# Start-up of the projection: first weight and activation chunks packed and split by k-tile, loads issued earlier, fewer warm-up matmuls, rotary steps re-spaced

A Trainium2 kernel in raw Bass, reviewed for correctness before it was run.

## The reference

~~~python
import jax, jax.numpy as jnp
from jax import lax
import numpy as np
D_MODEL = 2048
BATCH = 1
SEQ = 512
DEPTH = 1
CHUNK = 64
WINDOW = 128
WINDOW_CHUNKS = WINDOW // CHUNK
ROPE_THETA = 10000.0
EPS = 1e-6
Q_BLOCK = 128
MASK_VALUE = -1e30
A_HEADS = 16
A_KV_HEADS = 2
A_HEAD_DIM = 64
A_WIDTH = A_HEADS * A_HEAD_DIM
B_HEADS = 8
B_Q_LORA = 512
B_KV_LORA = 256
B_NOPE = 128
B_ROPE = 64
B_V = 128
B_WIDTH = B_HEADS * B_V
MIX_WIDTH = A_WIDTH + B_WIDTH
A_Q_COLS = A_WIDTH
A_K_COLS = A_KV_HEADS * A_HEAD_DIM
A_V_COLS = A_KV_HEADS * A_HEAD_DIM
A_G_COLS = A_WIDTH
B_CQ_COLS = B_Q_LORA
B_CKV_COLS = B_KV_LORA
B_KR_COLS = B_ROPE
B_G_COLS = B_WIDTH
IN_COLS = A_Q_COLS + A_K_COLS + A_V_COLS + A_G_COLS + B_CQ_COLS + B_CKV_COLS + B_KR_COLS + B_G_COLS
kernel_name = "hybrid_swa_sink_mla_gated_block"
def rms_norm(x, w):
    xf = x.astype(jnp.float32)
    y = xf * lax.rsqrt(jnp.mean(xf * xf, axis=-1, keepdims=True) + EPS)
    return (y * w.astype(jnp.float32)).astype(x.dtype)
def rope_tables(positions, dim):
    inv_freq = 1.0 / (ROPE_THETA ** (jnp.arange(0, dim, 2, dtype=jnp.float32) / dim))
    ang = positions.astype(jnp.float32)[:, None] * inv_freq[None, :]
    return jnp.cos(ang), jnp.sin(ang)
def apply_rope(t, cos, sin):
    half = t.shape[-1] // 2
    t1, t2 = t[..., :half], t[..., half:]
    c = cos[None, :, None, :].astype(t.dtype)
    s = sin[None, :, None, :].astype(t.dtype)
    return jnp.concatenate([t1 * c - t2 * s, t2 * c + t1 * s], axis=-1)
def split_columns(h):
    sizes = [A_Q_COLS, A_K_COLS, A_V_COLS, A_G_COLS, B_CQ_COLS, B_CKV_COLS, B_KR_COLS, B_G_COLS]
    offs = [int(o) for o in np.cumsum(sizes)[:-1]]
    return jnp.split(h, offs, axis=-1)
def swa_sink_attention(q, k, v, sinks):
    bsz, seq = q.shape[0], q.shape[1]
    n_chunks = seq // CHUNK
    groups = A_HEADS // A_KV_HEADS
    qc = q.reshape(bsz, n_chunks, CHUNK, A_KV_HEADS, groups, A_HEAD_DIM)
    def band(t):
        tc = t.reshape(bsz, n_chunks, CHUNK, A_KV_HEADS, A_HEAD_DIM)
        shifted = [jnp.pad(tc, ((0, 0), (j, 0), (0, 0), (0, 0), (0, 0)))[:, :n_chunks]
                   for j in range(WINDOW_CHUNKS - 1, -1, -1)]
        return jnp.concatenate(shifted, axis=2)
    kb, vb = band(k), band(v)
    scale = A_HEAD_DIM ** -0.5
    scores = jnp.einsum('bcqhgd,bckhd->bhgcqk', qc, kb).astype(jnp.float32) * scale
    chunk_idx = jnp.arange(n_chunks)[:, None]
    back = (WINDOW_CHUNKS - 1) - jnp.arange(WINDOW_CHUNKS * CHUNK)[None, :] // CHUNK
    valid = (chunk_idx - back) >= 0
    scores = jnp.where(valid[None, None, None, :, None, :], scores, MASK_VALUE)
    sink = jnp.broadcast_to(
        sinks.astype(jnp.float32).reshape(A_KV_HEADS, groups)[None, :, :, None, None, None],
        scores.shape[:-1] + (1,))
    probs = jax.nn.softmax(jnp.concatenate([scores, sink], axis=-1), axis=-1)[..., :-1]
    out = jnp.einsum('bhgcqk,bckhd->bcqhgd', probs.astype(v.dtype), vb)
    return out.reshape(bsz, seq, A_WIDTH)
def mla_attention(q_nope, q_rope, k_nope, k_rope, v):
    bsz, seq = q_nope.shape[0], q_nope.shape[1]
    n_blocks = seq // Q_BLOCK
    scale = (B_NOPE + B_ROPE) ** -0.5
    k_chunk = jnp.arange(seq) // CHUNK
    def to_blocks(t):
        return jnp.moveaxis(t.reshape((bsz, n_blocks, Q_BLOCK) + t.shape[2:]), 1, 0)
    def one_block(args):
        qn, qr, blk = args
        s = (jnp.einsum('bqhd,bkhd->bhqk', qn, k_nope)
             + jnp.einsum('bqhd,bkd->bhqk', qr, k_rope)).astype(jnp.float32) * scale
        q_chunk = (blk * Q_BLOCK + jnp.arange(Q_BLOCK)) // CHUNK
        allowed = k_chunk[None, :] <= q_chunk[:, None]
        s = jnp.where(allowed[None, None], s, MASK_VALUE)
        p = jax.nn.softmax(s, axis=-1)
        return jnp.einsum('bhqk,bkhd->bqhd', p.astype(v.dtype), v)
    out = lax.map(one_block, (to_blocks(q_nope), to_blocks(q_rope), jnp.arange(n_blocks)))
    out = jnp.moveaxis(out, 0, 1)
    return out.reshape(bsz, seq, B_WIDTH)
def setup_inputs(seed: int = 0) -> dict:
    key = jax.random.key(seed)
    ks = jax.random.split(key, 10)
    f32 = jnp.float32
    x = jax.random.normal(ks[0], (BATCH, SEQ, D_MODEL), f32)
    norm_in_w = 1.0 + 0.02 * jax.random.normal(ks[1], (D_MODEL,), f32)
    w_in = jax.random.normal(ks[2], (D_MODEL, IN_COLS), f32) * D_MODEL ** -0.5
    sinks_a = jax.random.normal(ks[3], (A_HEADS,), f32)
    q_a_norm_w = 1.0 + 0.02 * jax.random.normal(ks[4], (B_Q_LORA,), f32)
    w_q_b = jax.random.normal(ks[5], (B_Q_LORA, B_HEADS * (B_NOPE + B_ROPE)), f32) * B_Q_LORA ** -0.5
    kv_a_norm_w = 1.0 + 0.02 * jax.random.normal(ks[6], (B_KV_LORA,), f32)
    w_kv_b = jax.random.normal(ks[7], (B_KV_LORA, B_HEADS * (B_NOPE + B_V)), f32) * B_KV_LORA ** -0.5
    w_out = jax.random.normal(ks[8], (MIX_WIDTH, D_MODEL), f32) * MIX_WIDTH ** -0.5
    final_norm_w = 1.0 + 0.02 * jax.random.normal(ks[9], (D_MODEL,), f32)
    return {"x": x, "norm_in_w": norm_in_w, "w_in": w_in, "sinks_a": sinks_a,
            "q_a_norm_w": q_a_norm_w, "w_q_b": w_q_b, "kv_a_norm_w": kv_a_norm_w,
            "w_kv_b": w_kv_b, "w_out": w_out, "final_norm_w": final_norm_w}
def reference(x, norm_in_w, w_in, sinks_a, q_a_norm_w, w_q_b, kv_a_norm_w, w_kv_b, w_out, final_norm_w):
    bsz, seq = x.shape[0], x.shape[1]
    positions = jnp.arange(seq, dtype=jnp.int32)
    cos_a, sin_a = rope_tables(positions, A_HEAD_DIM)
    cos_b, sin_b = rope_tables(positions, B_ROPE)
    for _ in range(DEPTH):
        h = rms_norm(x, norm_in_w)
        proj = jnp.einsum('bsd,dc->bsc', h, w_in)
        a_q, a_k, a_v, a_g, b_cq, b_ckv, b_kr, b_g = split_columns(proj)
        qa = apply_rope(a_q.reshape(bsz, seq, A_HEADS, A_HEAD_DIM), cos_a, sin_a)
        ka = apply_rope(a_k.reshape(bsz, seq, A_KV_HEADS, A_HEAD_DIM), cos_a, sin_a)
        va = a_v.reshape(bsz, seq, A_KV_HEADS, A_HEAD_DIM)
        out_a = swa_sink_attention(qa, ka, va, sinks_a) * jax.nn.silu(a_g)
        qb = jnp.einsum('bsr,rc->bsc', rms_norm(b_cq, q_a_norm_w), w_q_b)
        qb = qb.reshape(bsz, seq, B_HEADS, B_NOPE + B_ROPE)
        qb_nope = qb[..., :B_NOPE]
        qb_rope = apply_rope(qb[..., B_NOPE:], cos_b, sin_b)
        kvb = jnp.einsum('bsr,rc->bsc', rms_norm(b_ckv, kv_a_norm_w), w_kv_b)
        kvb = kvb.reshape(bsz, seq, B_HEADS, B_NOPE + B_V)
        kb_nope, vb = kvb[..., :B_NOPE], kvb[..., B_NOPE:]
        kb_rope = apply_rope(b_kr[:, :, None, :], cos_b, sin_b)[:, :, 0, :]
        out_b = mla_attention(qb_nope, qb_rope, kb_nope, kb_rope, vb) * jax.nn.silu(b_g)
        mixed = jnp.concatenate([out_a, out_b], axis=-1)
        x = x + jnp.einsum('bsc,cd->bsd', mixed, w_out)
    return rms_norm(x, final_norm_w)
_drawn_inputs = setup_inputs
def setup_inputs(seed=0):
    import zlib
    import numpy as np
    out = dict(_drawn_inputs(seed))
    spreads = {}
    factors = {'norm_in_w': 8.0,
     'sinks_a': 8.0,
     'q_a_norm_w': 8.0,
     'kv_a_norm_w': 8.0,
     'final_norm_w': 2.786}
    for name, (base, spread) in spreads.items():
        noise = np.random.default_rng([zlib.crc32(name.encode()), seed]).standard_normal(out[name].shape)
        drawn = base * np.exp(spread * noise) if base else spread * noise
        out[name] = __import__('jax').numpy.asarray(drawn.astype(out[name].dtype))
    for name, factor in factors.items():
        out[name] = (out[name] * factor).astype(out[name].dtype)
    return out
~~~

## The kernel before

This version passed the check below.

Parts that the change does not touch are left out, as marked.

~~~python
from contextlib import ExitStack
import concourse.bass as bass
import numpy as np
from concourse import mybir
ALU = mybir.AluOpType
ACT = mybir.ActivationFunctionType
AX = mybir.AxisListType
F32 = mybir.dt.float32
F32R = mybir.dt.float32r
BF16 = mybir.dt.bfloat16
P = 128
D_MODEL, SEQ = 2048, 512
CHUNK = 64
EPS = 1e-6
MASK_VALUE = -1e30
A_HEADS, A_KV_HEADS, A_DIM = 16, 2, 64
B_HEADS, B_NOPE, B_ROPE, B_V = 8, 128, 64, 128
Q_LORA, KV_LORA = 512, 256
A_SCALE = A_DIM ** -0.5
B_SCALE = (B_NOPE + B_ROPE) ** -0.5
K_IN = D_MODEL // P
TOK = SEQ // P
A_TILES = A_HEADS * A_DIM // P
B_TILES = B_HEADS * B_V // P
MIX_TILES = A_TILES + B_TILES
CQ_T, CKV_T = Q_LORA // P, KV_LORA // P
CE = 1024
KV0 = 0
CQ0 = KV0 + 8
QA0 = CQ0 + 8
KR_AT = 6
QA_LAST = 13
SPLIT_A_AT = QA0 + 14
KR0 = QA0 + KR_AT
GT0 = QA0 + 16 + 2
PB0 = GT0 + 32
WO0 = PB0 + 12
CHUNKS = WO0 + 32
RAW, HL = 2, 4
XS = 4
WARM = 14
AHEAD = 3
T_CQ, T_KR, T_QA, T_GT = 4, 8, 9, 17
T_PB = T_GT + 16
PAIRS = B_HEADS // 2
PB_TILES = 7
A_QUADS, A_CHUNKS = 4, SEQ // CHUNK
AT_SCORES = [{2: 0, 5: 1, 8: 2, 11: 3}] * 4
AT_TRANSPOSE = [{5: 0, 8: 1, 11: 2, 14: 3}] * 4
AT_PV = [{7: 0, 10: 1, 13: 2, 16: 3}] * 4
Q_SPLIT_AT, GATED_AT = 13, 1
LATENT_AT, LATENT_LOW_AT = {9: 0, 10: 1, 12: 2, 13: 3}, {10: (0,), 11: (1,), 13: (2, 3)}
B_STEPS = ("S0 F S1 L F T0 S2 F T1 S3 F T2 S4 F T3 S5 F S6 F V0 T4 S7 F T5 F T6 F T7 F").split()
B_PIECES = [((4, (0, 1)),), ((4, (2, 3)),), ((5, (0, 1)),), ((5, (2, 3)),), ((0, (0, 1)),), ((6, (0, 1)),), ((6, (2, 3)),),
            ((3, (0, 1)),), ((1, (0, 1)),), ((2, (0, 1)),), ()]
CHUNK_OF_TILE = (0, 2, 2, 0, 0, 1, 1)
TILE_ORDER = (4, 5, 0, 6, 3, 1, 2)
TILE_POS = {j: n for n, j in enumerate(TILE_ORDER)}
SPLIT = {j: n for n, j in enumerate(j for j in TILE_ORDER if j != 4)}
B_SPLITS, B_OWN_SPLITS = {4: 5, 5: 0, 6: 6, 8: 3}, [{0: (1,), 1: (2,)}, {0: (1,), 1: (2,)}, {0: (1,), 1: (2,)}, {0: (1, 2)}]
B_CHUNKS = [{2: (5,), 4: (6,), 10: (7,)}, {1: (8,), 3: (9,), 10: (10,)}, {1: (11,), 3: (12,), 10: (13,)},
            {1: (14,), 4: (15,), 6: (16,), 8: (17,), 10: (18,)}]
B_ROTARY = [{3: (0,), 4: (1, 2), 5: (3,), 6: (4,), 7: (5,)}] + [{2: (0,), 3: (1,), 4: (2, 3), 5: (4,), 6: (5,)}] * 3
B_ROTARY_FIRST, B_ROTARY_SECOND, B_ROTARY_HIGH = 8, 1, (0, 1, 1, 0)
B_TAKE = (9, 7, 7, 7)
T_BANK = (6, 6, 7, 6, 6, 6, 5, 6)
M_AT = {3: 2, 5: 3, 7: 4, 9: 5, 10: 6}
OUT_PIECES = [2, 1, 1, 1, 1, 1, 2, 2, 2, 1, 2]
def build(nc, w_stream, x_t, x_nat, gains, final_w, tables, out):
    with ExitStack() as ctx:
        def sem(name):
            return ctx.enter_context(nc.semaphore(name))
        def bank(name):
            return ctx.enter_context(nc.psum_tensor(name, [P, 512], F32))
        base = (nc.sbuf_base + 31) // 32 * 32
        place = [base]
        def at(name, shape, dt, offset):
            return nc.alloc_sbuf_tensor_at(name, shape, dt, offset=offset)
# ... lines 79 to 85 left out
        KB = 1024
# ... lines 87 to 160 left out
        y = at("y", [P, TOK, D_MODEL], F32, r4)
        junk = at("junk", [P, SEQ], F32, r4 + 32 * KB)
        y_gained = at("y_gained", [P, SEQ], F32, r4 + 34 * KB)
        fin_t = at("fin_t", [P, 4], F32, region(16))
        HALF, BY_ACT = SEQ // 2, 896
        assert place[0] <= nc.sbuf_usable_end, place[0]
        xs_at = [xs[:, 0, :], xs[:, 1, :]] + [mixed[:, 2 * i:2 * i + 2, :].rearrange("p a b -> p (a b)") for i in range(2)]
        sq_at = [acc[:, :], sq[:, 0, :], sq[:, 1, :]] + [mixed[:, 2 * i:2 * i + 2, :].rearrange("p a b -> p (a b)") for i in range(2, 7)]
        B = [bank(f"bank{i}") for i in range(8)]
        def turned(w):
            u, n = w % 8, P * (w % 4 + 1)
            return B[T_BANK[u]][:, 0:n]
        w_landed = [sem(f"w_landed{i}") for i in range(RAW)]
        w_hi_ready, w_lo_ready, w_used = sem("w_hi_ready"), sem("w_lo_ready"), sem("w_used")
        x_landed = [sem(f"x_landed{i}") for i in range(XS)]
        x_first, x_hi_ready, x_lo_ready, x_squared, x_summed = sem("x_first"), sem("x_hi_ready"), sem("x_lo_ready"), sem("x_squared"), sem("x_summed")
        gains_landed, tables_landed, rot_landed = sem("gains_landed"), sem("tables_landed"), sem("rot_landed")
        fold_landed, kr_folded = sem("fold_landed"), sem("kr_folded")
        y0_landed, y_landed = sem("y0_landed"), sem("y_landed")
        consts_set = sem("consts_set")
        norm_hi, norm_sum, norm_total, norm_root, norm_recip = sem("norm_hi"), sem("norm_sum"), sem("norm_total"), sem("norm_root"), sem("norm_recip")
        proj_done, proj_evac, gate_evac = sem("proj_done"), sem("proj_evac"), sem("gate_evac")
        rotated, lat_scaled, lat_hi, lat_lo = sem("rotated"), sem("lat_scaled"), sem("lat_hi"), sem("lat_lo")
        v_turned, v_kept, squares = sem("v_turned"), sem("v_kept"), sem("squares")
        a_zeroed, a_q_hi, a_q_lo, a_kv_hi, a_kv_lo = sem("a_zeroed"), sem("a_q_hi"), sem("a_q_lo"), sem("a_kv_hi"), sem("a_kv_lo")
        a_scores, a_summed, a_max, a_shift, a_exp, a_recip, a_probs = sem("a_scores"), sem("a_summed"), sem("a_max"), sem("a_shift"), sem("a_exp"), sem("a_recip"), sem("a_probs")
        a_low = sem("a_low")
        a_turned, a_pt_hi, a_pt_lo, a_pv, a_out = sem("a_turned"), sem("a_pt_hi"), sem("a_pt_lo"), sem("a_pv"), sem("a_out")
        gate_silu, gated = sem("gate_silu"), sem("gated")
        cqs_split, b_hi, b_lo = sem("cqs_split"), sem("b_hi"), sem("b_lo")
        b_rot_evac, b_rot, b_rot_hi, b_rot_lo = sem("b_rot_evac"), sem("b_rot"), sem("b_rot_hi"), sem("b_rot_lo")
        b_mask, b_scores, b_max, b_exp, b_recip, b_probs = sem("b_mask"), sem("b_scores"), sem("b_max"), sem("b_exp"), sem("b_recip"), sem("b_probs")
        b_turned, b_pt_hi, b_pt_lo, b_pv, b_out = sem("b_turned"), sem("b_pt_hi"), sem("b_pt_lo"), sem("b_pv"), sem("b_out")
        m_hi, m_lo, m_lo_pool = sem("m_hi"), sem("m_lo"), sem("m_lo_pool")
        o_done, o_evac, o_squared, o_gained, o_sum, o_total, o_root = sem("o_done"), sem("o_evac"), sem("o_squared"), sem("o_gained"), sem("o_sum"), sem("o_total"), sem("o_root")
        o_recip, o_scaled, o_scaled_act, stored = sem("o_recip"), sem("o_scaled"), sem("o_scaled_act"), sem("stored")
        block = ctx.enter_context(nc.Block())
        @block.sync
        def _(sp):
            for j in range(8):
                if j >= RAW:
                    sp.wait_ge(w_lo_ready, j - 1)
                sp.dma_start(w_raw[:, j % RAW, :], w_stream[j, :, :]).then_inc(w_landed[j % RAW], 16)
                if j >= XS:
                    sp.wait_ge(x_lo_ready, j - XS + 1)
                    sp.wait_ge(x_squared, j - XS + 1)
                sp.dma_start(xs_at[j % XS], x_t[j, :, :]).then_inc(x_landed[j % XS], 16)
            with sp.Fori(0, (CHUNKS - 8) // RAW) as i:
                for s in range(RAW):
                    sp.wait_ge(w_lo_ready, RAW * i + (7 + s))
                    sp.dma_start(w_raw[:, s, :], w_stream[bass.ds(RAW * i + (8 + s), 1), :, :].rearrange("a p c -> (a p) c"))\
                        .then_inc(w_landed[s], 16)
            for t in range(TOK - 1):
                sp.wait_ge(o_scaled_act, t + 1)
                sp.dma_start(out[0, P * t:P * t + P, 0:CE], y[:, t, 0:CE]).then_inc(stored, 16)
                sp.wait_ge(o_scaled, t + 1)
                sp.dma_start(out[0, P * t:P * t + P, CE:], y[:, t, CE:]).then_inc(stored, 16)
            sp.wait_ge(o_scaled, TOK)
            sp.dma_start(out[0, P * 3:, 3 * SEQ:], y[:, 3, 3 * SEQ:]).then_inc(stored, 16)
            sp.wait_ge(o_scaled, TOK + 1)
            sp.dma_start(out[0, P * 3:, BY_ACT:3 * SEQ], y[:, 3, BY_ACT:3 * SEQ]).then_inc(stored, 16)
            sp.wait_ge(stored, 16 * (2 * TOK + 1))
        @block.gpsimd
        def _(pool):
            def low_part(c, s):
                pool.wait_ge(w_hi_ready, c + 1)
                pool.tensor_tensor(w_lo[:, s % HL, :], w_raw[:, s % RAW, :], w_hi[:, s % HL, :].bitcast(F32), ALU.subtract)\
                    .then_inc(w_lo_ready, 1)
            def b_tile_low(p, j):
                n, par = 6 * p + SPLIT[j], p % 2
# ... lines 231 to 235 left out
                else:
                    dst, hi = (kn_lo, kn_hi) if j in (0, 3) else (qn_lo, qn_hi)
                    dst, hi = dst[par][:, j in (3, 6), :], hi[par][:, j in (3, 6), :]
                pool.tensor_tensor(dst, src, hi.bitcast(F32), ALU.subtract).then_inc(b_lo, 1)
            def mixed_low(j):
                pool.wait_ge(m_hi, j + 1)
# ... lines 242 to 245 left out
            b_head = PB0 + AHEAD + 2
            pool.wait_ge(w_lo_ready, 8)
            with pool.Fori(8 // HL, KR0 // HL) as i:
                for s in range(HL):
# ... lines 250 to 252 left out
            for c in range(KR0, KR0 + 2):
                own = w_hi[:, c % HL, :].rearrange("p (k c) -> p k c", k=8)[:, :, 64:]
                pool.wait_ge(w_hi_ready, c + 1)
                pool.tensor_tensor(own, w_raw[:, c % RAW, :].rearrange("p (k c) -> p k c", k=8)[:, :, 64:], own.bitcast(F32), ALU.subtract)\
                    .then_inc(w_lo_ready, 1)
            assert (KR0 + 2) % HL == 0
            with pool.Fori((KR0 + 2) // HL, b_head // HL) as i:
# ... lines 260 to 284 left out
                    low_part(8 * n + (head + s), head + s)
                    if s == 4:
                        pool.wait_ge(y_landed, 16 * 4)
                        for t in range(TOK):
                            pool.wait_ge(o_squared, 4 * n + (t + 2))
                            cols = bass.ds(SEQ * n, SEQ)
                            pool.tensor_tensor(y[:, t, cols], y[:, t, cols], fw[:, cols], ALU.mult).then_inc(o_gained, 1)
        @block.scalar
        def _(act):
            def high_part(c, s):
                act.wait_ge(w_landed[s % RAW], 8 * (c - s % RAW) + 16)
                if not isinstance(c, int) or c >= HL:
                    act.wait_ge(w_used, c - (HL - 1))
                act.activation(w_hi[:, s % HL, :], w_raw[:, s % RAW, :], ACT.Copy).then_inc(w_hi_ready, 1)
            def x_high(j):
                act.wait_ge(x_landed[j % XS], 16 * (j // XS + 1))
                for h in range(2):
                    k = 2 * j + h
                    ins = act.activation(x_hi[:, k, :], xs_at[j % XS][:, SEQ * h:SEQ * h + SEQ], ACT.Copy, scale=g_in[:, k:k + 1])
                    if k == 0:
                        ins.then_inc(x_first, 1)
                ins.then_inc(x_hi_ready, 1)
            def x_square(j):
                act.activation(sq_at[j], xs_at[j % XS], ACT.Square).then_inc(x_squared, 1)
            act.dma_start(gain[:, :], gains[:, :]).then_inc(gains_landed, 16)
            act.dma_start(ident[:, :], tables[:, 0:P]).then_inc(tables_landed, 16)
            def preload(func):
                act.activation(preloaded[:, :], eps[:, :], func)
            act.wait_ge(consts_set, 1)
            preload(ACT.Copy)
            high_part(0, 0)
            act.wait_ge(gains_landed, 16)
            x_high(0)
            high_part(1, 1)
            x_high(1)
            x_square(0)
            high_part(2, 2)
            act.dma_start(cos_r[:, :], tables[:, P:P + SEQ]).then_inc(tables_landed, 16)
            act.dma_start(sin_r[:, :], tables[:, P + SEQ:P + 2 * SEQ]).then_inc(tables_landed, 16)
            act.dma_start(fold[:, :], tables[:, P + 2 * SEQ:]).then_inc(fold_landed, 16)
            def root(n, total, width):
                act.wait_ge(norm_total, n)
                act.wait_ge(consts_set, 1)
                act.activation(t2[:, :], total, ACT.Sqrt, bias=eps[:, :], scale=1.0 / width).then_inc(norm_root, 1)
            def a_split_k(t):
                act.wait_ge(a_scores, 4 * t)
                act.activation(k_parts[:, 0, CHUNK:], k_dup[:, t // 2, :], ACT.Copy).then_inc(a_kv_hi, 1)
            def a_split_v(t):
                act.wait_ge(a_pv, 4 * t + 1)
                g = t // 2
                act.activation(va[:, :, 0, :], v_f[:, :, 64 * g:64 * g + 64], ACT.Copy).then_inc(a_kv_hi, 1)
            def a_split_q(t):
                act.wait_ge(a_scores, 4 * t)
# ... lines 338 to 341 left out
            for c in range(GT0):
# ... lines 343 to 356 left out
                if c == QA0:
                    act.wait_ge(proj_evac, T_KR)
                    act.activation(sq[:, 0, :], ckv[:, :, :].rearrange("p a b -> p (a b)"), ACT.Square).then_inc(squares, 1)
                    act.activation(sq[:, 1, :], cq[:, 0:2, :].rearrange("p a b -> p (a b)"), ACT.Square).then_inc(squares, 1)
                    act.wait_ge(norm_sum, 1)
                    act.activation(acc[:, :], cq[:, 2:4, :].rearrange("p a b -> p (a b)"), ACT.Square).then_inc(squares, 1)
                if c == QA0 + 4:
                    root(2, B[4][:, :], KV_LORA)
                    act.wait_ge(norm_recip, 2)
                    root(3, B[5][:, :], Q_LORA)
                    act.wait_ge(lat_scaled, 1)
                    act.activation(ckv_hi[:, :, :], ckv[:, :, :], ACT.Copy).then_inc(lat_hi, 1)
            def a_exps(t, u):
                slot = u % 2
# ... lines 371 to 376 left out
            def a_pt_high(t, u):
                act.wait_ge(a_turned, A_QUADS * t + u + 3)
                act.wait_ge(a_pv, A_QUADS * t + u + 1)
                act.activation(pta_hi[:, :], B[6][:, :], ACT.Copy).then_inc(a_pt_hi, 1)
            def a_low_halves(t, i):
                act.wait_ge(a_pv, A_QUADS * t + i + 2)
                by_head = B[7][:, :].rearrange("p (c m e q) -> p e m c q", c=2, m=2, e=2)
                act.activation(o_low[0:64, :, :, :], by_head[64:128, 0], ACT.Copy)
                act.activation(o_low[64:128, :, :, :], by_head[0:64, 1], ACT.Copy).then_inc(a_low, 1)
            for t in range(4):
                for hf in range(17):
# ... lines 388 to 401 left out
                    if hf in LATENT_AT and t == 3:
                        act.wait_ge(w_used, GT0 + 28)
                        k = LATENT_AT[hf]
                        act.activation(cqs_hi[:, k, :], cq[:, k, :], ACT.Copy).then_inc(cqs_split, 1)
                    if hf == 12 and t == 3:
                        act.wait_ge(w_used, GT0 + 30)
                        act.dma_start(cos_b[0][:, :], tables[:, P:P + SEQ]).then_inc(rot_landed, 16)
                        act.dma_start(sin_b[0][:, :], tables[:, P + SEQ:P + 2 * SEQ]).then_inc(rot_landed, 16)
                if t == 1:
                    a_split_v(2)
# ... lines 412 to 415 left out
            def b_rotary_high(p, h):
                own = slice(64 * h, 64 * h + 64)
                act.wait_ge(b_rot, p + 1)
                act.activation(qr[p % 2][own, h, :], t3[own, :], ACT.Copy, scale=B_SCALE).then_inc(b_rot_hi, 1)
            def b_tile_high(p, j):
                idx, n = PB_TILES * p + TILE_POS[j], 6 * p + SPLIT[j]
# ... lines 422 to 429 left out
                else:
                    dst, src = {0: kn_hi, 3: kn_hi, 5: qn_hi, 6: qn_hi}[j][par][:, {0: 0, 3: 1, 5: 0, 6: 1}[j], :], bk[:, :]
                act.activation(dst, src, ACT.Copy, scale=scale).then_inc(b_hi, 1)
            def b_expo(w):
                u = w % 8
# ... lines 435 to 438 left out
            def b_pt_high(w):
# ... lines 440 to 443 left out
                act.activation(ptb_hi[:, 0:i + 1, P * i:P * i + P], turned(w).rearrange("p (a b) -> p a b", a=i + 1),
                               ACT.Copy).then_inc(b_pt_hi, 1)
            def mixed_high(j):
                if j == 0:
# ... lines 448 to 456 left out
                if j >= 4:
                    act.wait_ge(b_out, 2 * (j - 4) + 3)
                act.activation(mx_hi[j][:, :, :], mixed[:, 2 * j:2 * j + 2, :], ACT.Copy).then_inc(m_hi, 1)
            act.wait_ge(w_used, PB0)
            b_tile_high(0, 5)
            b_rotary_high(0, 0)
# ... lines 463 to 469 left out
            for p in range(PAIRS):
                f = 0
                for step in B_STEPS:
# ... lines 473 to 479 left out
                    elif step[0] == "F":
                        if p == 0 and f == 2:
                            act.wait_ge(gated, 8)
                            act.dma_start(cos_b[1][:, :], tables[:, P:P + SEQ]).then_inc(rot_landed, 16)
                            act.dma_start(sin_b[1][:, :], tables[:, P + SEQ:P + 2 * SEQ]).then_inc(rot_landed, 16)
                        for j in B_OWN_SPLITS[p].get(f, ()):
                            b_tile_high(p, j)
# ... lines 487 to 506 left out
            def out_squares(n):
                for t in range(TOK):
                    act.wait_ge(o_evac, 4 * n + (t + 5))
                    act.wait_ge(o_squared, 4 * n + (t + 1))
                    act.activation(junk[:, :], y[:, t, bass.ds(SEQ * n, SEQ)], ACT.Square, accum_out=sumsq[:, t, bass.ds(n, 1)]).then_inc(o_squared, 1)
            act.sem_inc(o_squared, 1)
            for s in range(4, 8):
# ... lines 514 to 523 left out
            for t in range(TOK - 1):
                act.wait_ge(o_evac, 12 + t + 5)
                act.wait_ge(o_squared, 12 + t + 1)
                act.activation(junk[:, :], y[:, t, 3 * SEQ:], ACT.Square, accum_out=sumsq[:, t, 3:4]).then_inc(o_squared, 1)
                act.wait_ge(o_sum, t + 1)
                act.activation(fin[:, t, 1:2], fin[:, t, 0:1], ACT.Sqrt, bias=eps[:, :], scale=1.0 / D_MODEL).then_inc(o_root, 1)
                act.wait_ge(o_recip, t + 1)
                act.wait_ge(o_gained, 8 + t + 1)
                act.activation(y[:, t, 0:CE], y[:, t, 0:CE], ACT.Copy, scale=fin[:, t, 2:3]).then_inc(o_scaled_act, 1)
            act.wait_ge(o_evac, 12 + 3 + 5)
            act.wait_ge(o_squared, 12 + 3 + 1)
            act.activation(junk[:, 0:HALF], y[:, 3, 3 * SEQ:3 * SEQ + HALF], ACT.Square, accum_out=fin_t[:, 0:1]).then_inc(o_squared, 1)
            act.wait_ge(o_squared, 12 + 3 + 2)
            act.wait_ge(o_sum, 4)
            act.activation(fin_t[:, 3:4], fin_t[:, 0:1], ACT.Identity, bias=fin_t[:, 2:3], scale=1.0 / D_MODEL).then_inc(o_squared, 1)
            act.wait_ge(o_squared, 12 + 3 + 3)
            act.wait_ge(o_sum, 5)
            act.activation(fin[:, 3, 1:2], fin_t[:, 1:2], ACT.Sqrt, bias=fin_t[:, 3:4], scale=1.0 / D_MODEL).then_inc(o_root, 1)
            act.wait_ge(o_recip, 4)
            act.wait_ge(o_gained, 12)
            act.activation(y[:, 3, 0:BY_ACT], y[:, 3, 0:BY_ACT], ACT.Copy, scale=fin[:, 3, 2:3]).then_inc(o_scaled_act, 1)
            act.wait_ge(o_scaled_act, 4)
            act.dma_start(out[0, P * 3:, 0:BY_ACT], y[:, 3, 0:BY_ACT]).then_inc(stored, 16)
        @block.vector
        def _(dve):
# ... lines 549 to 551 left out
            dve.sem_inc(a_pt_lo, 1)
            dve.sem_inc(a_out, 1)
            dve.sem_inc(b_pt_lo, 1)
            dve.sem_inc(b_out, 1)
            dve.sem_inc(o_evac, 4)
            dve.wait_ge(gains_landed, 16)
            dve.tensor_scalar(neg_sinks[:, :], sinks, -1.0, None, ALU.mult).then_inc(consts_set, 1)
            def w_low(c):
                dve.wait_ge(w_hi_ready, c + 1)
                dve.tensor_tensor(w_lo[:, c % HL, :], w_raw[:, c % RAW, :], w_hi[:, c % HL, :].bitcast(F32), ALU.subtract).then_inc(w_lo_ready, 1)
            def x_sum(i):
                dve.wait_ge(x_squared, i + 1)
                if i >= 2:
                    dve.wait_ge(x_summed, i - 1)
                dve.tensor_tensor(acc[:, :], acc[:, :], sq_at[i], ALU.add).then_inc(x_summed, 1)
            for j in range(8):
                w_low(j)
                for h in range(2):
                    k = 2 * j + h
                    if k == 0:
                        dve.wait_ge(x_first, 1)
                    else:
                        dve.wait_ge(x_hi_ready, j + 1)
                    ins = dve.scalar_tensor_tensor(out=x_lo[:, k, :], in0=xs_at[j % XS][:, SEQ * h:SEQ * h + SEQ], scalar=g_in[:, k:k + 1],
                                                   op0=ALU.mult, in1=x_hi[:, k, :].bitcast(F32), op1=ALU.subtract)
                ins.then_inc(x_lo_ready, 1)
                if j >= 2:
                    x_sum(j - 1)
            x_sum(7)
            dve.wait_ge(tables_landed, 48)
            dve.wait_ge(x_summed, 7)
            dve.tensor_copy(ones_r[:, :], ones[:, :])
            def halves(total, hi, lo, n):
                dve.wait_ge(norm_hi, 2 * n - 1)
                dve.tensor_copy(hi[:, :], total).then_inc(norm_hi, 1)
                dve.wait_ge(norm_hi, 2 * n)
                return dve.tensor_tensor(lo[:, :], total, hi[:, :].bitcast(F32), ALU.subtract)
            dve.tensor_tensor(t1[:, :], acc[:, 0:SEQ], acc[:, SEQ:CE], ALU.add).then_inc(norm_hi, 1)
            halves(t1[:, :], t2_r, t3_r, 1).then_inc(norm_sum, 1)
            dve.wait_ge(norm_root, 1)
# ... lines 592 to 640 left out
            dve.wait_ge(lat_hi, 1)
            dve.tensor_tensor(ckv_lo[:, :, :], ckv[:, :, :], ckv_hi[:, :, :].bitcast(F32), ALU.subtract).then_inc(lat_lo, 1)
            dve.wait_ge(v_turned, 1)
            for h in range(2):
# ... lines 645 to 657 left out
            dve.wait_ge(lat_hi, 2)
            dve.tensor_tensor(kr_lo[:, :], B[5][:, :], kr_hi[:, :].bitcast(F32), ALU.subtract).then_inc(lat_lo, 1)
            dve.wait_ge(norm_total, 3)
            dve.wait_ge(lat_lo, 1)
# ... lines 662 to 699 left out
            def a_pt_low(t, u):
                dve.wait_ge(a_pt_hi, A_QUADS * t + u + 1)
                dve.tensor_tensor(pta_lo[:, :], B[6][:, :], pta_hi[:, :].bitcast(F32), ALU.subtract).then_inc(a_pt_lo, 1)
            def a_take(t, i):
                dve.wait_ge(a_low, A_QUADS * t + i + 1)
# ... lines 705 to 710 left out
            def a_split_k(t):
                dve.wait_ge(a_kv_hi, t + 1)
                dve.tensor_tensor(k_parts[:, 1, CHUNK:], k_dup[:, t // 2, :], k_parts[:, 0, CHUNK:].bitcast(F32), ALU.subtract).then_inc(a_kv_lo, 1)
            def a_split_v(t):
                dve.wait_ge(a_kv_hi, t + 2)
# ... lines 716 to 808 left out
            def b_normalise(w):
# ... lines 810 to 814 left out
                dve.wait_ge(b_turned, w + 1)
                dve.tensor_scalar(pb[:, u % 4, 0:n], B[4 + u % 2][:, 0:n], st_b[:, u % 4, 3:4], None, ALU.mult).then_inc(b_probs, 1)
            def b_pt_low(w):
                i = w % 4
                dve.wait_ge(b_pt_hi, w + 1)
                dve.tensor_tensor(ptb_lo[:, 0:i + 1, P * i:P * i + P], turned(w).rearrange("p (a b) -> p a b", a=i + 1),
                                  ptb_hi[:, 0:i + 1, P * i:P * i + P].bitcast(F32), ALU.subtract).then_inc(b_pt_lo, 1)
            def b_take(head):
                dve.wait_ge(b_pv, head + 2)
# ... lines 824 to 880 left out
            dve.wait_ge(m_hi, 8)
            dve.tensor_tensor(mx_lo[7][:, :, :], mixed[:, 14:16, :], mx_hi[7][:, :, :].bitcast(F32), ALU.subtract).then_inc(m_lo, 1)
            dve.wait_ge(y0_landed, 16)
            def residual(n, t):
# ... lines 885 to 893 left out
            for t in range(TOK - 1):
# ... lines 895 to 903 left out
                ys = y[:, t, 2 * SEQ:3 * SEQ]
                dve.tensor_scalar(ys, ys, fin[:, t, 2:3], None, ALU.mult).then_inc(o_scaled, 1)
            dve.reduce_sum(fin[:, 3, 0:1], sumsq[:, 3, 0:3], AX.X).then_inc(o_total, 1)
            dve.wait_ge(o_total, 1)
# ... lines 908 to 920 left out
            dve.wait_ge(o_squared, 12 + 3 + 2)
            dve.tensor_scalar(y[:, 3, 3 * SEQ:], y_gained[:, :], fin[:, 3, 2:3], None, ALU.mult).then_inc(o_scaled, 1)
            dve.wait_ge(o_gained, 12)
            ys = y[:, 3, BY_ACT:3 * SEQ]
            dve.tensor_scalar(ys, ys, fin[:, 3, 2:3], None, ALU.mult).then_inc(o_scaled, 1)
        @block.tensor
        def _(pe):
            def three(dst, ah, al, bh, bl, start, stop, frees_chunk=False):
                ins = pe.matmul(dst, ah, bh, start=start, stop=False)
                if frees_chunk:
                    ins.then_inc(w_used, int(frees_chunk))
                pe.matmul(dst, al, bh, start=False, stop=False)
                return pe.matmul(dst, ah, bl, start=False, stop=stop)
            def columns(s, banks, tiles, ks, frees_chunk, width=SEQ):
                for ct in tiles:
# ... lines 936 to 939 left out
                    if ks[-1] == K_IN - 1:
                        ins.then_inc(proj_done, 1)
            def rotary_key(half):
                for n in range(8):
                    k, both = 8 * half + n, w_hi[:, (KR0 + half) % HL, P * n:P * n + P]
                    ins = pe.matmul(B[4][:, :], both, x_hi[:, k, :], start=k == 0, stop=False)
                    if n == 0:
                        ins.then_inc(w_used, 1)
                    ins = pe.matmul(B[4][:, :], both, x_lo[:, k, :], start=False, stop=k == K_IN - 1)
                if half == 1:
                    ins.then_inc(proj_done, 1)
            pe.sem_inc(a_turned, 2)
            pe.sem_inc(a_pv, 1)
            pe.sem_inc(b_turned, 4)
            pe.sem_inc(b_pv, 1)
            pe.wait_ge(consts_set, 2)
            for n in range(WARM):
                if n == 12:
                    pe.wait_ge(w_hi_ready, 1)
                pe.matmul(B[7][:, 0:P], ones[:, :], ones[:, :], start=True, stop=True)
            for k in range(2):
                if k == 0:
                    pe.wait_ge(x_first, 1)
                else:
                    pe.wait_ge(x_hi_ready, 1)
                for ct in range(4):
                    o = SEQ * k + P * ct
                    pe.matmul(B[ct][:, :], w_hi[:, 0, o:o + P], x_hi[:, k, :], start=k == 0, stop=False)
                if k == 0:
                    pe.wait_ge(w_lo_ready, 1)
                for ct in range(4):
                    o = SEQ * k + P * ct
                    pe.matmul(B[ct][:, :], w_lo[:, 0, o:o + P], x_hi[:, k, :], start=False, stop=False)
            pe.wait_ge(x_lo_ready, 1)
            for k in range(2):
                for ct in range(4):
                    o = SEQ * k + P * ct
                    pe.matmul(B[ct][:, :], w_hi[:, 0, o:o + P], x_lo[:, k, :], start=False, stop=False)
            for s in range(1, 8):
                pe.wait_ge(w_lo_ready, KV0 + s + 1)
                pe.wait_ge(x_lo_ready, s + 1)
                for ct in range(4):
                    columns(KV0 + s, (0, 1, 2, 3), (ct,), (2 * s, 2 * s + 1), ct == 0)
            pe.wait_ge(consts_set, 2)
            def added(bk, table, hi, lo):
                pe.matmul(bk[:, :], table[:, :], hi[:, :], start=True, stop=False)
                return pe.matmul(bk[:, :], table[:, :], lo[:, :], start=False, stop=True)
            pe.wait_ge(norm_sum, 1)
            added(B[7], ones_r, t2_r, t3_r).then_inc(norm_total, 1)
            for s in range(8):
                pe.wait_ge(w_lo_ready, CQ0 + s + 1)
                for ct in range(4):
                    if s == 0 and ct == 3:
                        pe.wait_ge(norm_root, 1)
                    columns(CQ0 + s, (4, 5, 6, 7), (ct,), (2 * s, 2 * s + 1), ct == 0)
            for s in range(QA_LAST):
                first = s < 8
                if s == KR_AT:
                    pe.wait_ge(norm_root, 2)
                    for kr in range(2):
                        pe.wait_ge(w_lo_ready, KR0 + kr + 1)
                        rotary_key(kr)
                c = QA0 + s + (2 if s >= KR_AT else 0)
                pe.wait_ge(w_lo_ready, c + 1)
                for ct in range(4):
                    if s == 7 and ct == 2:
# ... lines 1006 to 1017 left out
                if s == 3:
                    pe.wait_ge(proj_evac, T_KR)
                    pe.wait_ge(tables_landed, 48)
                    for c in range(A_CHUNKS):
                        ins = pe.transpose(B[6 + c // 4][:, P * (c % 4):P * (c % 4) + P], v_t[:, CHUNK * c:CHUNK * c + P], ident[:, :])
# ... lines 1023 to 1027 left out
            for ct in range(4):
                for s in range(QA_LAST, 16):
                    c = QA0 + s + 2
                    if ct == 0:
                        pe.wait_ge(w_lo_ready, c + 1)
                    columns(c, (4, 5, 6, 7), (ct,), (2 * (s % 8), 2 * (s % 8) + 1), ct == (0 if s == QA_LAST else 3))
            pe.wait_ge(proj_evac, T_QA + 4)
# ... lines 1035 to 1067 left out
            for t in range(4):
                for hf in range(16):
# ... lines 1070 to 1079 left out
                    if hf % 2 == 0:
                        pe.wait_ge(w_lo_ready, 8 * t + (GT0 + s + 1))
                    for ct in (0, 1) if hf % 2 == 0 else (2, 3):
                        if s == 0:
# ... lines 1084 to 1098 left out
            def b_project(p, j, ks):
# ... lines 1100 to 1104 left out
                if ks[0] == 0:
                    bank_free(idx)
                    pe.wait_ge(w_lo_ready, c + 1)
                if j in (1, 2):
                    for tt in range(2):
# ... lines 1110 to 1126 left out
            def b_score(w):
# ... lines 1128 to 1139 left out
                pe.matmul(dst, qr[par][:, h, q], kr_lo[:, 0:n], start=False, stop=False)
                three(dst, qn_hi[par][:, h, q], qn_lo[par][:, h, q], kn_hi[par][:, h, 0:n], kn_lo[par][:, h, 0:n], False, True).then_inc(b_scores, 1)
            def b_transpose(w):
                pe.wait_ge(b_probs, w + 1)
# ... lines 1144 to 1181 left out
            for p in range(PAIRS):
                f = 0
                for step in B_STEPS:
# ... lines 1185 to 1193 left out
                    else:
# ... lines 1195 to 1197 left out
                        else:
                            done = sum(OUT_PIECES[:f])
                            for piece in range(done, done + OUT_PIECES[f]):
                                s, t = divmod(piece, 4)
                                if t == 0:
                                    pe.wait_ge(w_lo_ready, WO0 + s + 1)
                                    mixed_split(s)
                                if s == 0:
# ... lines 1206 to 1209 left out
            def out_chunks(n, chunks):
                for s in chunks:
                    pe.wait_ge(w_lo_ready, 8 * n + (WO0 + s + 1))
                    mixed_split(s)
                    for t in range(TOK):
# ... lines 1215 to 1221 left out
            for t in range(TOK):
                for s in range(4, 8):
                    if t == 0:
                        pe.wait_ge(w_lo_ready, WO0 + 24 + s + 1)
                    out_rows(3, s, t, t == 0 and s == 4)
def laid_out_weights(w_in, w_q_b, w_kv_b, w_out):
# ... lines 1228 to 1256 left out
def rotary_tables():
# ... lines 1258 to 1264 left out
    fold = np.tile(np.eye(P // 2), (2, 2))
    return np.ascontiguousarray(np.concatenate([np.eye(P), cos, sin, fold], axis=1).astype(np.float32))
def kernel(x, norm_in_w, w_in, sinks_a, q_a_norm_w, w_q_b, kv_a_norm_w, w_kv_b, w_out, final_norm_w):
    import concourse.bacc as bacc
    from concourse.bass_utils import run_bass_kernel_spmd
    x, norm_in_w, w_in, sinks_a, q_a_norm_w, w_q_b, kv_a_norm_w, w_kv_b, w_out, final_norm_w = (
        np.asarray(a) for a in (x, norm_in_w, w_in, sinks_a, q_a_norm_w, w_q_b, kv_a_norm_w, w_kv_b, w_out, final_norm_w))
    arrays = {
        "w_stream": laid_out_weights(w_in, w_q_b, w_kv_b, w_out),
        "x_t": np.ascontiguousarray(x[0].T.reshape(8, 2, P, SEQ).transpose(0, 2, 1, 3).reshape(8, P, CE)),
        "x_nat": np.ascontiguousarray(x),
        "gains": np.ascontiguousarray(np.concatenate(
            [norm_in_w.reshape(K_IN, P).T, q_a_norm_w.reshape(CQ_T, P).T, kv_a_norm_w.reshape(CKV_T, P).T,
             np.broadcast_to(sinks_a.reshape(4, 1, 2, 2).transpose(3, 0, 1, 2)[:, None], (2, 64, 4, 2, 2)).reshape(P, 16)], axis=1)),
        "final_w": np.ascontiguousarray(np.broadcast_to(final_norm_w[None, :], (P, D_MODEL))),
        "tables": rotary_tables(),
    }
    nc = bacc.Bacc("TRN2", target_bir_lowering=False, num_devices=1)
    args = [nc.dram_tensor(name, a.shape, mybir.dt.from_np(a.dtype), kind="ExternalInput").ap() for name, a in arrays.items()]
    args.append(nc.dram_tensor("out", (1, SEQ, D_MODEL), F32, kind="ExternalOutput").ap())
    build(nc, *args)
    r = run_bass_kernel_spmd(nc, [arrays], core_ids=[0])
    return r.results[0]["out"]
~~~

## The change

The change lets the tensor engine start real work sooner. The host packs the first k-tile's weights and activations into one transfer and the second k-tile's into another, both landing in `xs`. ScalarE and VectorE then share the rounding to high parts in half-width pieces, and the first matmuls follow those pieces. Chunk 1 is also multiplied in high, low-weight and low-activation passes as its parts become ready. `w_raw` slot 0 is left free for chunk 2, so the stream runs further ahead, and two rotary steps move one filler later.

~~~diff
--- before.py
+++ after.py
@@ -37,9 +37,9 @@
 WO0 = PB0 + 12
 CHUNKS = WO0 + 32
 RAW, HL = 2, 4
 XS = 4
-WARM = 14
+WARM = 8
 AHEAD = 3
 T_CQ, T_KR, T_QA, T_GT = 4, 8, 9, 17
 T_PB = T_GT + 16
 PAIRS = B_HEADS // 2
@@ -59,9 +59,9 @@
 SPLIT = {j: n for n, j in enumerate(j for j in TILE_ORDER if j != 4)}
 B_SPLITS, B_OWN_SPLITS = {4: 5, 5: 0, 6: 6, 8: 3}, [{0: (1,), 1: (2,)}, {0: (1,), 1: (2,)}, {0: (1,), 1: (2,)}, {0: (1, 2)}]
 B_CHUNKS = [{2: (5,), 4: (6,), 10: (7,)}, {1: (8,), 3: (9,), 10: (10,)}, {1: (11,), 3: (12,), 10: (13,)},
             {1: (14,), 4: (15,), 6: (16,), 8: (17,), 10: (18,)}]
-B_ROTARY = [{3: (0,), 4: (1, 2), 5: (3,), 6: (4,), 7: (5,)}] + [{2: (0,), 3: (1,), 4: (2, 3), 5: (4,), 6: (5,)}] * 3
+B_ROTARY = [{3: (0,), 4: (1,), 5: (2, 3), 6: (4,), 7: (5,)}] + [{2: (0,), 3: (1,), 4: (2,), 5: (3, 4), 6: (5,)}] * 3
 B_ROTARY_FIRST, B_ROTARY_SECOND, B_ROTARY_HIGH = 8, 1, (0, 1, 1, 0)
 B_TAKE = (9, 7, 7, 7)
 T_BANK = (6, 6, 7, 6, 6, 6, 5, 6)
 M_AT = {3: 2, 5: 3, 7: 4, 9: 5, 10: 6}
@@ -172,8 +172,9 @@
             return B[T_BANK[u]][:, 0:n]
         w_landed = [sem(f"w_landed{i}") for i in range(RAW)]
         w_hi_ready, w_lo_ready, w_used = sem("w_hi_ready"), sem("w_lo_ready"), sem("w_used")
         x_landed = [sem(f"x_landed{i}") for i in range(XS)]
+        second_landed, w_first, k0_low = sem("second_landed"), sem("w_first"), sem("k0_low")
         x_first, x_hi_ready, x_lo_ready, x_squared, x_summed = sem("x_first"), sem("x_hi_ready"), sem("x_lo_ready"), sem("x_squared"), sem("x_summed")
         gains_landed, tables_landed, rot_landed = sem("gains_landed"), sem("tables_landed"), sem("rot_landed")
         fold_landed, kr_folded = sem("fold_landed"), sem("kr_folded")
         y0_landed, y_landed = sem("y0_landed"), sem("y_landed")
@@ -196,16 +197,18 @@
         o_recip, o_scaled, o_scaled_act, stored = sem("o_recip"), sem("o_scaled"), sem("o_scaled_act"), sem("stored")
         block = ctx.enter_context(nc.Block())
         @block.sync
         def _(sp):
-            for j in range(8):
-                if j >= RAW:
+            sp.dma_start(xs_at[0], w_stream[0, :, :]).then_inc(w_landed[0], 16)
+            sp.dma_start(xs_at[1], x_t[0, :, :]).then_inc(second_landed, 16)
+            for j in range(1, 8):
+                if j > RAW:
                     sp.wait_ge(w_lo_ready, j - 1)
                 sp.dma_start(w_raw[:, j % RAW, :], w_stream[j, :, :]).then_inc(w_landed[j % RAW], 16)
-                if j >= XS:
-                    sp.wait_ge(x_lo_ready, j - XS + 1)
-                    sp.wait_ge(x_squared, j - XS + 1)
-                sp.dma_start(xs_at[j % XS], x_t[j, :, :]).then_inc(x_landed[j % XS], 16)
+                if j >= XS - 1:
+                    sp.wait_ge(x_lo_ready, max(1, j - XS + 1))
+                    sp.wait_ge(x_squared, max(1, j - XS + 1))
+                sp.dma_start(xs_at[(j + 1) % XS], x_t[j, :, :]).then_inc(x_landed[(j + 1) % XS], 16)
             with sp.Fori(0, (CHUNKS - 8) // RAW) as i:
                 for s in range(RAW):
                     sp.wait_ge(w_lo_ready, RAW * i + (7 + s))
                     sp.dma_start(w_raw[:, s, :], w_stream[bass.ds(RAW * i + (8 + s), 1), :, :].rearrange("a p c -> (a p) c"))\
@@ -296,30 +299,37 @@
                 if not isinstance(c, int) or c >= HL:
                     act.wait_ge(w_used, c - (HL - 1))
                 act.activation(w_hi[:, s % HL, :], w_raw[:, s % RAW, :], ACT.Copy).then_inc(w_hi_ready, 1)
             def x_high(j):
-                act.wait_ge(x_landed[j % XS], 16 * (j // XS + 1))
+                q = (j + 1) % XS
+                act.wait_ge(x_landed[q], 16 * ((j + 1) // XS + (q >= 2)))
                 for h in range(2):
                     k = 2 * j + h
-                    ins = act.activation(x_hi[:, k, :], xs_at[j % XS][:, SEQ * h:SEQ * h + SEQ], ACT.Copy, scale=g_in[:, k:k + 1])
-                    if k == 0:
-                        ins.then_inc(x_first, 1)
+                    ins = act.activation(x_hi[:, k, :], xs_at[q][:, SEQ * h:SEQ * h + SEQ], ACT.Copy, scale=g_in[:, k:k + 1])
                 ins.then_inc(x_hi_ready, 1)
             def x_square(j):
-                act.activation(sq_at[j], xs_at[j % XS], ACT.Square).then_inc(x_squared, 1)
+                if j == 0:
+                    act.activation(sq_at[0].rearrange("p (a b) -> p a b", a=2), xs[:, :, SEQ:], ACT.Square).then_inc(x_squared, 1)
+                else:
+                    act.activation(sq_at[j], xs_at[(j + 1) % XS], ACT.Square).then_inc(x_squared, 1)
             act.dma_start(gain[:, :], gains[:, :]).then_inc(gains_landed, 16)
-            act.dma_start(ident[:, :], tables[:, 0:P]).then_inc(tables_landed, 16)
             def preload(func):
                 act.activation(preloaded[:, :], eps[:, :], func)
             act.wait_ge(consts_set, 1)
             preload(ACT.Copy)
-            high_part(0, 0)
+            act.wait_ge(w_landed[0], 16)
+            for u in range(2):
+                half = slice(SEQ // 2 * u, SEQ // 2 * u + SEQ // 2)
+                act.activation(w_hi[:, 0, half], xs[:, 0, half], ACT.Copy).then_inc(w_first, 1)
+            act.wait_ge(second_landed, 16)
+            act.activation(w_hi[:, 0, SEQ:], xs[:, 1, 0:SEQ], ACT.Copy).then_inc(w_hi_ready, 1)
             act.wait_ge(gains_landed, 16)
-            x_high(0)
+            act.activation(x_hi[:, 1, :], xs[:, 1, SEQ:], ACT.Copy, scale=g_in[:, 1:2]).then_inc(x_hi_ready, 1)
             high_part(1, 1)
             x_high(1)
             x_square(0)
             high_part(2, 2)
+            act.dma_start(ident[:, :], tables[:, 0:P]).then_inc(tables_landed, 16)
             act.dma_start(cos_r[:, :], tables[:, P:P + SEQ]).then_inc(tables_landed, 16)
             act.dma_start(sin_r[:, :], tables[:, P + SEQ:P + 2 * SEQ]).then_inc(tables_landed, 16)
             act.dma_start(fold[:, :], tables[:, P + 2 * SEQ:]).then_inc(fold_landed, 16)
             def root(n, total, width):
@@ -563,18 +573,29 @@
                 dve.wait_ge(x_squared, i + 1)
                 if i >= 2:
                     dve.wait_ge(x_summed, i - 1)
                 dve.tensor_tensor(acc[:, :], acc[:, :], sq_at[i], ALU.add).then_inc(x_summed, 1)
-            for j in range(8):
+            def x_low(k, raw):
+                return dve.scalar_tensor_tensor(out=x_lo[:, k, :], in0=raw, scalar=g_in[:, k:k + 1], op0=ALU.mult,
+                                                in1=x_hi[:, k, :].bitcast(F32), op1=ALU.subtract)
+            dve.wait_ge(w_landed[0], 16)
+            for u in range(2):
+                half = slice(SEQ // 2 * u, SEQ // 2 * u + SEQ // 2)
+                dve.tensor_scalar(x_hi[:, 0, half], xs[:, 0, SEQ + SEQ // 2 * u:SEQ + SEQ // 2 * u + SEQ // 2], g_in[:, 0:1], None, ALU.mult)\
+                    .then_inc(x_first, 1)
+            dve.wait_ge(w_first, 2)
+            dve.tensor_tensor(w_lo[:, 0, 0:SEQ], xs[:, 0, 0:SEQ], w_hi[:, 0, 0:SEQ].bitcast(F32), ALU.subtract).then_inc(k0_low, 1)
+            dve.wait_ge(x_first, 2)
+            x_low(0, xs[:, 0, SEQ:]).then_inc(k0_low, 1)
+            dve.wait_ge(w_hi_ready, 1)
+            dve.tensor_tensor(w_lo[:, 0, SEQ:], xs[:, 1, 0:SEQ], w_hi[:, 0, SEQ:].bitcast(F32), ALU.subtract).then_inc(w_lo_ready, 1)
+            dve.wait_ge(x_hi_ready, 1)
+            x_low(1, xs[:, 1, SEQ:]).then_inc(x_lo_ready, 1)
+            for j in range(1, 8):
                 w_low(j)
+                dve.wait_ge(x_hi_ready, j + 1)
                 for h in range(2):
-                    k = 2 * j + h
-                    if k == 0:
-                        dve.wait_ge(x_first, 1)
-                    else:
-                        dve.wait_ge(x_hi_ready, j + 1)
-                    ins = dve.scalar_tensor_tensor(out=x_lo[:, k, :], in0=xs_at[j % XS][:, SEQ * h:SEQ * h + SEQ], scalar=g_in[:, k:k + 1],
-                                                   op0=ALU.mult, in1=x_hi[:, k, :].bitcast(F32), op1=ALU.subtract)
+                    ins = x_low(2 * j + h, xs_at[(j + 1) % XS][:, SEQ * h:SEQ * h + SEQ])
                 ins.then_inc(x_lo_ready, 1)
                 if j >= 2:
                     x_sum(j - 1)
             x_sum(7)
@@ -953,30 +974,44 @@
             pe.sem_inc(b_turned, 4)
             pe.sem_inc(b_pv, 1)
             pe.wait_ge(consts_set, 2)
             for n in range(WARM):
-                if n == 12:
-                    pe.wait_ge(w_hi_ready, 1)
+                if n == 7:
+                    pe.wait_ge(w_first, 1)
                 pe.matmul(B[7][:, 0:P], ones[:, :], ones[:, :], start=True, stop=True)
-            for k in range(2):
-                if k == 0:
-                    pe.wait_ge(x_first, 1)
-                else:
-                    pe.wait_ge(x_hi_ready, 1)
-                for ct in range(4):
-                    o = SEQ * k + P * ct
-                    pe.matmul(B[ct][:, :], w_hi[:, 0, o:o + P], x_hi[:, k, :], start=k == 0, stop=False)
-                if k == 0:
-                    pe.wait_ge(w_lo_ready, 1)
-                for ct in range(4):
-                    o = SEQ * k + P * ct
-                    pe.matmul(B[ct][:, :], w_lo[:, 0, o:o + P], x_hi[:, k, :], start=False, stop=False)
-            pe.wait_ge(x_lo_ready, 1)
-            for k in range(2):
-                for ct in range(4):
-                    o = SEQ * k + P * ct
-                    pe.matmul(B[ct][:, :], w_hi[:, 0, o:o + P], x_lo[:, k, :], start=False, stop=False)
-            for s in range(1, 8):
+            for ct in range(4):
+                if ct % 2 == 0:
+                    pe.wait_ge(w_first, ct // 2 + 1)
+                for u in range(2):
+                    half = slice(SEQ // 2 * u, SEQ // 2 * u + SEQ // 2)
+                    pe.wait_ge(x_first, u + 1)
+                    pe.matmul(B[ct][:, half], w_hi[:, 0, P * ct:P * ct + P], x_hi[:, 0, half], start=u == 0, stop=False)
+            pe.wait_ge(k0_low, 1)
+            for ct in range(4):
+                pe.matmul(B[ct][:, :], w_lo[:, 0, P * ct:P * ct + P], x_hi[:, 0, :], start=False, stop=False)
+            pe.wait_ge(k0_low, 2)
+            for ct in range(4):
+                pe.matmul(B[ct][:, :], w_hi[:, 0, P * ct:P * ct + P], x_lo[:, 0, :], start=False, stop=False)
+            for c, k_tiles in ((0, (1,)), (1, (2, 3))):
+                pe.wait_ge(w_hi_ready, c + 1)
+                pe.wait_ge(x_hi_ready, c + 1)
+                for k in k_tiles:
+                    for ct in range(4):
+                        o = SEQ * (k % 2) + P * ct
+                        ins = pe.matmul(B[ct][:, :], w_hi[:, c, o:o + P], x_hi[:, k, :], start=False, stop=False)
+                        if k == 2 and ct == 0:
+                            ins.then_inc(w_used, 1)
+                pe.wait_ge(w_lo_ready, c + 1)
+                for k in k_tiles:
+                    for ct in range(4):
+                        o = SEQ * (k % 2) + P * ct
+                        pe.matmul(B[ct][:, :], w_lo[:, c, o:o + P], x_hi[:, k, :], start=False, stop=False)
+                pe.wait_ge(x_lo_ready, c + 1)
+                for k in k_tiles:
+                    for ct in range(4):
+                        o = SEQ * (k % 2) + P * ct
+                        pe.matmul(B[ct][:, :], w_hi[:, c, o:o + P], x_lo[:, k, :], start=False, stop=False)
+            for s in range(2, 8):
                 pe.wait_ge(w_lo_ready, KV0 + s + 1)
                 pe.wait_ge(x_lo_ready, s + 1)
                 for ct in range(4):
                     columns(KV0 + s, (0, 1, 2, 3), (ct,), (2 * s, 2 * s + 1), ct == 0)
@@ -1278,8 +1313,11 @@
              np.broadcast_to(sinks_a.reshape(4, 1, 2, 2).transpose(3, 0, 1, 2)[:, None], (2, 64, 4, 2, 2)).reshape(P, 16)], axis=1)),
         "final_w": np.ascontiguousarray(np.broadcast_to(final_norm_w[None, :], (P, D_MODEL))),
         "tables": rotary_tables(),
     }
+    w_first, x_first = arrays["w_stream"][0].copy(), arrays["x_t"][0].copy()
+    arrays["w_stream"][0] = np.concatenate([w_first[:, :SEQ], x_first[:, :SEQ]], axis=1)
+    arrays["x_t"][0] = np.concatenate([w_first[:, SEQ:], x_first[:, SEQ:]], axis=1)
     nc = bacc.Bacc("TRN2", target_bir_lowering=False, num_devices=1)
     args = [nc.dram_tensor(name, a.shape, mybir.dt.from_np(a.dtype), kind="ExternalInput").ap() for name, a in arrays.items()]
     args.append(nc.dram_tensor("out", (1, SEQ, D_MODEL), F32, kind="ExternalOutput").ap())
     build(nc, *args)
~~~

## The check

The check is the build for the chip, then a run in the instruction-level simulator with its race detector on. The run must end, and the outputs must be finite and agree with the reference within bounds. The ways it can end:

A. it passes
B. a data race: two accesses to the same memory (SBUF, PSUM or DRAM) that nothing orders, a PSUM bank conflict among them
C. a semaphore race: a wait that different increments can meet, or an increment or clear that is not ordered with a wait and can change what the wait sees
D. deadlock or hang: instructions wait on each other for ever, whether the build finds the cycle, the simulator stops, or the run times out
E. NaN or inf turns up in an output or on the way
F. wrong values: finite, but they differ from the reference by more than the check allows
G. a read of memory that was never written or still holds another tile's data, or an access out of bounds
H. the build refuses the kernel: no space, an operand or instruction that the hardware rules do not allow, or a check of the builder such as low-precision accumulation
I. the chip stops the program with an error

## The review, before the run

**Weight-landing semaphores (highest risk).** Chunk 0 now goes to `xs_at[0]` with `.then_inc(w_landed[0], 16)`. In the loop, j=1 uses `w_landed[1]`. At j=2 the guard `if j > RAW` is 2 > 2, which is false, and the `x` guard `if j >= XS - 1` has not fired either. SP therefore issues chunk 2 into `w_raw[:, 0, :]`, again with `.then_inc(w_landed[0], 16)`, having waited for nothing.

Two DMAs can thus be in flight on one semaphore. Meanwhile ScalarE and VectorE both execute `wait_ge(w_landed[0], 16)`, and both mean chunk 0.

The destinations differ, so the missing guard is harmless for the bytes of `w_raw[0]`, which has no earlier reader. The count is another matter. The Trainium skill's DMA page says a transfer's 16 increments come from engines that finish independently. It adds that completion is not FIFO per issuing engine, and that two in-flight DMAs sharing a semaphore can satisfy an earlier threshold together. For example, 12 increments from chunk 0 and 4 from chunk 2 meet the wait while part of `xs[:, 0, :]` is stale.

The old code was safe. Its j=2 waited for `w_lo_ready >= 1`, which follows ScalarE's wait on chunk 0. Elsewhere the kernel also keeps separate counts: `fold_landed` apart from `tables_landed`, `y0_landed` apart from `y_landed`, and the new `second_landed`. No line orders chunk 2's increment after the two waits for 16.

**Activation-landing semaphores.** `x_landed[q]` expects 16 for j=1,2,3,4 (q=2,3,0,1) and 32 for j=5,6,7 (q=2,3,0), which matches the issues. Second uses of a slot wait for its consumers, so these are safe.

**Reuse of `xs`.** j=3 overwrites `xs[:, 0, :]` after `x_lo_ready >= 1` and `x_squared >= 1`. The first follows every VectorE read of the packed slots, and the second follows the ScalarE copies and the square. j=4 reuses slot 1 under the same counts. j=5,6,7 wait for 2, 3 and 4, which match chunks 1, 2 and 3. Safe.

**`w_raw`.** j=3 waits for `w_lo_ready >= 2`, so chunk 1 is consumed. The later Fori thresholds are unchanged. Safe.

**`w_hi`, `w_lo`, `x_hi`, `x_lo` for chunk 0.** `w_first` and `w_hi_ready` come from ScalarE; `x_first` and `k0_low` come from VectorE. PE waits for each half before using it. VectorE waits for `x_first >= 2` before reading its own output in `x_low(0, ...)`. Safe.

**`w_used`.** The single increment at `k == 2 and ct == 0` follows every chunk-0 matmul. The loop from s=2 supplies the next one, so the old count is kept.

**PSUM.** Each bank's first half-width matmul has `start=u == 0` and the second has start false. The first clears the written-bits of the whole bank, so the second overwrites columns 256 to 511. Later matmuls accumulate. All three products appear for k=0 to 3. Safe.

**Layout and numerics.** The host concatenation matches the slices read: `xs[:, 0, SEQ:]` is k=0's activations and `xs[:, 1, 0:SEQ]` is k=1's weights. The square reads `xs[:, :, SEQ:]`, shape [128, 2, 512], into `acc` viewed alike. VectorE's product into `x_hi` replaces ScalarE's scaled copy, and `x_lo` is taken against what was stored.

**Deadlock.** ScalarE's pre-loop waits need only the constants, the gains and transfers SP has issued without blocking. Of SP's transfers, j=3's waits need chunks 0 and 1 only. `ident` moves later, but its users wait for the total of 48. No cycle was found.

**Rotary.** Step order is preserved and the last step stays in place. Part of this code is not shown, so a small doubt remains.

The least trustworthy place is `w_landed[0]` at j=2, with the two waits for 16.

Chances: A 20%, B 7%, C 63%, D 4%, E 0.5%, F 2%, G 1%, H 2%, I 0.5%.

Forecast: C

## The result

The version failed with a semaphore race.

~~~text
SemaphoreRace: Activation (I-469) waits for semaphore $100 w_landed0 >= 16, which can be met by SP (I-148) (incremented it to 16) and also by SP (I-152) (incremented it to 32): on hardware the wait may pass after either.
~~~

## The repair

A later version passed the same check. Against the failing version:

~~~diff
--- before.py
+++ after.py
@@ -195,19 +195,21 @@
         m_hi, m_lo, m_lo_pool = sem("m_hi"), sem("m_lo"), sem("m_lo_pool")
         o_done, o_evac, o_squared, o_gained, o_sum, o_total, o_root = sem("o_done"), sem("o_evac"), sem("o_squared"), sem("o_gained"), sem("o_sum"), sem("o_total"), sem("o_root")
         o_recip, o_scaled, o_scaled_act, stored = sem("o_recip"), sem("o_scaled"), sem("o_scaled_act"), sem("stored")
         block = ctx.enter_context(nc.Block())
         @block.sync
         def _(sp):
             sp.dma_start(xs_at[0], w_stream[0, :, :]).then_inc(w_landed[0], 16)
             sp.dma_start(xs_at[1], x_t[0, :, :]).then_inc(second_landed, 16)
             for j in range(1, 8):
-                if j > RAW:
+                if j == RAW:
+                    sp.wait_ge(k0_low, 1)
+                elif j > RAW:
                     sp.wait_ge(w_lo_ready, j - 1)
                 sp.dma_start(w_raw[:, j % RAW, :], w_stream[j, :, :]).then_inc(w_landed[j % RAW], 16)
                 if j >= XS - 1:
                     sp.wait_ge(x_lo_ready, max(1, j - XS + 1))
                     sp.wait_ge(x_squared, max(1, j - XS + 1))
                 sp.dma_start(xs_at[(j + 1) % XS], x_t[j, :, :]).then_inc(x_landed[(j + 1) % XS], 16)
             with sp.Fori(0, (CHUNKS - 8) // RAW) as i:
                 for s in range(RAW):
                     sp.wait_ge(w_lo_ready, RAW * i + (7 + s))
~~~

## Why

**The lines.** SP opens with `sp.dma_start(xs_at[0], w_stream[0, :, :]).then_inc(w_landed[0], 16)`. In the loop that follows, the only wait placed ahead of the weight transfer in the body is under `if j > RAW`, and `RAW` is 2.

**Order of events on SP.**
- Chunk 0 adds 16 to `w_landed[0]`.
- `x_t[0]` adds 16 to `second_landed`.
- j=1: chunk 1 adds 16 to `w_landed[1]`. `x_t[1]` follows without a wait, since 1 >= `XS - 1` = 3 is false.
- j=2: 2 > 2 is false, so chunk 2 goes out at once with `.then_inc(w_landed[j % RAW], 16)`. As 2 % 2 = 0, this is `w_landed[0]` again, now on its way to 32.

These are five transfers with no wait between them. If SP's instructions are numbered one after another, chunk 0 is I-148 and chunk 2 is I-152, which fits the message. The Activation wait of 16 on this semaphore is `act.wait_ge(w_landed[0], 16)`, which is meant for chunk 0. Nothing makes that wait finish before chunk 2's increments begin. The value 16 can then be reached with chunk 2's help, and this is the checker's complaint.

The version before did not have this. Its `if j >= RAW` made j=2 wait for `w_lo_ready` >= 1, which VectorE raised only after ScalarE had passed its wait on chunk 0. Chunk 0 now lands in `xs`, so slot 0 of `w_raw` needs no such guard for its bytes. The guard was dropped, but it had also been keeping the semaphore's two uses apart.

**The repair.** The effective lines are `if j == RAW:` and `sp.wait_ge(k0_low, 1)`. The first increment of `k0_low` sits on VectorE's subtraction for `w_lo[:, 0, 0:SEQ]`. VectorE reaches it only after its own `dve.wait_ge(w_landed[0], 16)` and after `dve.wait_ge(w_first, 2)`. ScalarE raises `w_first` only after `act.wait_ge(w_landed[0], 16)`. So when `k0_low` is 1, both waits for 16 have passed, and only then is chunk 2 issued. Chunk 0 alone can meet either wait.

This cures the fault, because it adds a real ordering. It adds no cycle: `k0_low` needs chunk 0, the gains and the constants, none of which waits for chunk 2. The change from `if` to `elif` leaves j=3 and later as they were. No line of the repair is unrelated.

Restoring `j >= RAW` would give the same ordering, through `w_lo_ready` >= 1, but that point also needs the second packed transfer, so it comes later (not run). A semaphore of its own for chunk 0 would also separate the counts. It would, however, shift the thresholds in `high_part`, where c=2 expects 8 * 2 + 16 = 32 (not run).

**Not settled.** The message names only the Activation wait. VectorE's identical wait is open by the same reasoning, but no report on it is shown. The time cost of the added wait is not shown either.

## On a chip

It could do harm: the Trainium skill's page "DMA: Bandwidth & Descriptors" says that two transfers in flight on one semaphore can satisfy the earlier threshold together, and reports partitions read stale on trn2 for this reason. Here ScalarE or VectorE could read parts of `xs[:, 0, :]` before chunk 0 has landed and spoil the first k-tile's products. No chip run of this kernel is shown, so how often it would happen is unknown.

## The review in hindsight

The review was right, on the right line. The deciding step was evaluating the guard at the boundary trip: "At j=2 the guard `if j > RAW` is 2 > 2, which is false". It then saw that the harmless case for the bytes of `w_raw[0]` did not settle the matter, since `j % RAW` returns to `w_landed[0]`.

It also compared with the old guard and showed which ordering that had supplied. It named both waits of 16, the ScalarE one that the tool reported and the VectorE one that the same repair covers. No real flaw shows in the reasoning.

## What to carry to other kernels

When a transfer is moved to a different buffer and a reuse guard is relaxed because the bytes no longer clash, check the semaphore separately: the guard may also have kept a second transfer from counting towards the first one's wait. For every semaphore shared by several transfers, where some wait asks for less than the total, find the line that makes each waiter pass, or the transfers it counts land in full, before the next increment is issued, and evaluate loop guards at the boundary trip with real numbers. In the passing version that line is a wait on `k0_low`, a later product of both waiters.
